# A change to a kernel

A Trainium2 kernel in raw Bass. Each change is traced through the code before it is run; then its result is given, and at the end why.

## The inputs

From the reference program:

~~~python
D_MODEL = 1024
BATCH = 1
SEQ = 1024
DEPTH = 1
D_MIX = D_MODEL
D_ATTN = D_MIX // 2
D_POOL = D_MIX - D_ATTN
HEAD_DIM = 64
N_Q_HEADS = D_ATTN // HEAD_DIM
N_KV_HEADS = 2
Q_PER_KV = N_Q_HEADS // N_KV_HEADS
D_KV = N_KV_HEADS * HEAD_DIM
WINDOW = 128
BLOCK = 128
N_BUCKETS = 32
MAX_DISTANCE = 128
POOL_WINDOWS = (2, 4, 8, 16)
N_POOL_GROUPS = len(POOL_WINDOWS)
POOL_GROUP = D_POOL // N_POOL_GROUPS
D_IN = 2 * D_ATTN + 2 * D_KV + 2 * D_POOL
EPS = 1e-6
NEG = -1e30
CHUNK = 64
N_PREV_CHUNKS = 8
BAND_CHUNKS = N_PREV_CHUNKS + 1
N_HEADS = 16
D_ATTN_2 = N_HEADS * HEAD_DIM
D_CONV = D_MODEL
CONV_WIDTH = 3
MAX_REL = 256
D_FF = 4 * D_MODEL
N_BRANCHES = 2
NEG_INF = -1e30
_drawn_inputs = setup_inputs
def setup_inputs(seed=0):
    out = dict(first_inputs(seed))
    for name, value in second_inputs(seed + 1).items():
        if name != "x":
            out[name + "_2"] = value
    return out
def setup_inputs(seed=0):
    import zlib
    import numpy as np
    out = dict(_drawn_inputs(seed))
    spreads = {}
    factors = {'attn_sink': 8.0,
     'q_norm_g_2': 8.0,
     'k_norm_g_2': 8.0,
     'rel_bias_2': 3.345,
     'conv_b_2': 7.381,
     'b_gate_2': 8.0}
    for name, (base, spread) in spreads.items():
        noise = np.random.default_rng([zlib.crc32(name.encode()), seed]).standard_normal(out[name].shape)
        drawn = base * np.exp(spread * noise) if base else spread * noise
        out[name] = __import__('jax').numpy.asarray(drawn.astype(out[name].dtype))
    for name, factor in factors.items():
        out[name] = (out[name] * factor).astype(out[name].dtype)
    return out
~~~

## The kernel

This version passes the check below. Parts that the changes do not touch are left out, as marked.

~~~python
import concourse.bass as bass
from concourse import mybir
from contextlib import ExitStack
import numpy as np
P = 128
T = 1024
NT = T // P
D = 1024
KB = D // P
CW = 256
HD = 64
EPS = 1e-6
# ... lines 13 to 19 left out
    def __init__(self, eng, sem, base=0):
        self.eng, self.sem, self.base, self.n = eng, sem, base, 0
# ... lines 22 to 27 left out
class Tally:
    def __init__(self, sem, base=0):
        self.sem, self.base = sem, base
    def at(self, n):
        return self.sem, self.base + n
def program(nc, io, out):
    ctx = ExitStack()
    with ctx:
        def sb(stack, name, shape, dt=F32):
            return stack.enter_context(nc.sbuf_tensor(name, shape, dt))
        def sem(name):
            return ctx.enter_context(nc.semaphore(name))
        def dram(name, shape):
            return nc.dram_tensor(name, shape, F32, kind="Internal").ap()
# ... lines 42 to 44 left out
        qkv2 = dram("qkv2_tm", (T, 3072))
        feat2 = dram("feat2_fm", (5120, T))
        bcx2, gate2 = feat2[0:3072, :], feat2[3072:5120, :]
        ext1 = dram("ext1", (8, P, 512))
        ext2 = dram("ext2", (16, P, 768))
        spare_x = dram("spare_x", (2, P, 4, 512))
# ... lines 51 to 54 left out
        w_raw = sb(ctx, "w_raw", [P, KB, CW])
        w_hi = [sb(ctx, f"w_hi{s}", [P, KB, CW], F32R) for s in range(2)] + [None]
        w_lo = [sb(ctx, f"w_lo{s}", [P, KB, CW], F32R) for s in range(2)] + [None]
# ... lines 58 to 61 left out
        ps = ctx.enter_context(nc.psum_tensor("ps", [P, 8, 512], F32))
        segs = []
        def seg(w, row0, col0, count, wide=0):
            start = segs[-1][1] if segs else 0
            segs.append((start, start + count, w, row0, col0, wide))
            return start
        seg(io["w_in"], 0, 0, 7)
# ... lines 69 to 75 stand in the diff
        W_OUT2 = seg(io["w_out_2"], 0, 0, 4, wide=2)
        W_MLP = []
        for g in range(8):
            W_MLP.append((seg(io["w_up_2"], 0, 512 * g, 2), seg(io["w_down_2"], 512 * g, 0, 2, wide=1)))
        N_CHUNKS = segs[-1][1]
        raw_in = sem("raw_in")
        hi_done = sem("hi_done")
        split_done = sem("split_done")
        def halved(tile):
            return tile[:, :, :].rearrange("p (k a) n -> p k (a n)", a=2)
        def slot_of(n):
            if n in (W_OUT1 + 2, W_OUT2 + 2):
                return 2
            if n in (W_OUT1 + 3, W_OUT2 + 3):
                return slot_of(n - 3)
            return (n + (W_V2 <= n < W_OUT2 + 2)) % 2
        def load_weights(sp, first, last):
            for s0, s1, w, row0, col0, wide in segs:
                lo, hi = max(s0, first), min(s1, last)
                halves = wide == 2
                wv = [w[row0 + h * 512:row0 + h * 512 + (D // 2 if wide else D), :].rearrange("(k p) n -> p k n", p=P)
                      for h in range(2 if halves else 1)]
                def one(n, c):
                    if not (isinstance(n, int) and n == 0):
                        sp.wait_ge(split_done, n)
                    if wide:
                        h, col = (c % 2, c // 2) if halves else (0, c)
                        sp.dma_start(halved(w_raw), wv[h][:, :, col0 + 512 * col:col0 + 512 * (col + 1)]).then_inc(raw_in, 16)
                    else:
                        sp.dma_start(w_raw[:, :, :], wv[0][:, :, bass.ds(c * CW + col0, CW)]).then_inc(raw_in, 16)
                if hi - lo > 2 and lo > 0 and not wide:
                    with sp.Fori(0, hi - lo) as i:
                        one(i + lo, i + (lo - s0))
                else:
                    for n in range(lo, hi):
                        one(n, n - s0)
        def pieces(slot, high_ready):
            for k in range(0, KB, 2):
                hi = nc.gpsimd.tensor_tensor(w_hi[slot][:, k:k + 2, :], w_raw[:, k:k + 2, :],
                                             zero[:, 0:1].unsqueeze(2).to_broadcast([P, 2, CW]), ALU.add)
            hi.then_inc(hi_done, 1)
            high_ready()
            for k in range(0, KB, 2):
                lo = nc.gpsimd.tensor_tensor(w_lo[slot][:, k:k + 2, :], w_raw[:, k:k + 2, :],
                                             w_hi[slot][:, k:k + 2, :].bitcast(F32), ALU.subtract)
            lo.then_inc(split_done, 1)
        def split_weights(pool, first, last, start, used, rolled=True):
# ... lines 123 to 145 left out
        def three_passes(out_of, lhs_hi, lhs_lo, rhs_hi, rhs_lo, outs, first, final):
            last = None
            for n, (lhs, rhs) in enumerate(((lhs_hi, rhs_hi), (lhs_hi, rhs_lo), (lhs_lo, rhs_hi))):
                for o in outs:
                    last = nc.tensor.matmul(out_of(o), lhs, rhs(o), start=first and n == 0, stop=final and n == 2)
            return last
# ... lines 152 to 179 left out
        ev_fm = sem("ev_fm")
        fm_units = [0]
        def fm_unit(pe, n, slot, fb, u, psl, ready=None, freed=None):
# ... lines 183 to 200 left out
                                    lambda _: a_lo[:, k, h * 512:(h + 1) * 512], (0,), k == 0, k == KB - 1)
            return last
# ... lines 203 to 209 stand in the diff
            slots = 4
            opened = 6
            with ExitStack() as mem:
                phase_turn()
                yconv = sb(mem, "yconv", [P, KB, T])
                stage = sb(mem, "stage_g", [P, 2, T])
# ... lines 216 to 242 left out
                def _(pe):
                    def unit(w, done, ready=None, release=False):
                        n, slot, psl = start + w // 2, slot_of(start + w // 2), (w + 2) % 4
                        if w % 2 == 0:
                            pe.wait_ge(split_done, n + 1)
                        for k in range(KB):
# ... lines 249 to 251 left out
                            last = three_passes(lambda h: ps[:, 2 * psl + h, :], w_hi[slot][:, k, cols], w_lo[slot][:, k, cols],
                                                lambda h: a_hi[:, k, h * 512:(h + 1) * 512],
                                                lambda h: a_lo[:, k, h * 512:(h + 1) * 512], (0, 1), k == 0, k == KB - 1)
# ... lines 255 to 272 stand in the diff
                    pe.wait_ge(ev_fm, u0 + 19)
                    for k in range(KB // 2):
# ... lines 275 to 279 left out
                def _(act):
                    for ready in feat_stored:
                        act.wait_ge(*ready)
                    act.dma_start(cw[:, :, :], io["conv_w_2"]).then_inc(c_par, 16)
                    act.dma_start(cb[:, :], io["conv_b_2"]).then_inc(c_par, 16)
                    act.dma_start(gb[:, :], io["b_gate_2"]).then_inc(b_in, 16)
                    def conv_load(f):
                        if f >= 2:
                            act.wait_ge(c_done, f - 1)
                        for n in range(3):
                            act.dma_start(cin[n][:, f % 2, :], bcx2[n * D + f * P:n * D + (f + 1) * P, :]
                                          ).then_inc(c_in[f % 2], 16)
# ... lines 292 to 299 stand in the diff
                        if w >= 2:
# ... lines 301 to 307 stand in the diff
                        elif source:
                            act.wait_ge(mm_fm, u0 + 8 * source)
                        else:
                            act.wait_ge(mm_gate, GATES)
                        if source == 1:
                            act.wait_ge(c_done, k + 1)
                        if source == 2:
                            act.wait_ge(added, k + 1)
                        nc.scalar.activation(a_hi[:, k, :], row(source, k), ACT.Copy).then_inc(n_hi.sem, 1)
                    conv_load(0)
# ... lines 318 to 338 stand in the diff
                            for k in range(KB):
                                high(v // 8 + 1, k)
                @block.vector
                def _(dve):
                    link = Chain(dve, c_self)
                    def conv(f):
                        s, acc = f % 2, yconv[:, f, :]
                        dve.wait_ge(c_in[s], (f // 2 + 1) * 48)
                        link(nc.vector.tensor_tensor(cu[:, 2:T + 2], cin[1][:, s, :], cin[2][:, s, :], ALU.mult))
                        link(nc.vector.tensor_scalar(acc, cu[:, 0:T], cw[:, 0, f:f + 1], cb[:, f:f + 1], ALU.mult, ALU.add))
                        for j in (1, 2):
                            link(nc.vector.scalar_tensor_tensor(acc, cu[:, j:T + j], cw[:, j, f:f + 1], acc, ALU.mult, ALU.add))
                        nc.vector.tensor_tensor(acc, acc, cin[0][:, s, :], ALU.mult).then_inc(c_done, 1)
                    def low(source, k):
                        dve.wait_ge(n_hi.sem, hi0 + 8 * source + k + 1)
                        nc.vector.tensor_tensor(a_lo[:, k, :], row(source, k), a_hi[:, k, :].bitcast(F32),
# ... lines 355 to 365 stand in the diff
                                low(1, k)
# ... lines 367 to 370 left out
                        dve.wait_ge(mm_fm, u0 + v + 1)
                        if v < 8:
                            nc.vector.tensor_tensor(res[:, v, :], both_banks(v % 4), gt[:, v % slots, :],
                                                    ALU.mult).then_inc(ev_fm, 1)
                        else:
                            if v > 8:
                                dve.wait_ge(added, v - 8)
# ... lines 378 to 385 stand in the diff
            return opened, (ev_fm, u0 + 20)
# ... lines 387 to 394 left out
        def wide_unit(t, bank, slot, h):
            high, low = halved(w_hi[slot]), halved(w_lo[slot])
# ... lines 397 to 405 left out
        def phase_first():
            WIN, LEFT = 3 * P, 4
# ... lines 408 to 427 left out
            def place(n):
                return n // 16, n % 16 // 2, n % 2
# ... lines 430 to 951 left out
                again[f"bias_in{n}"] = (s_, 64)
# ... lines 953 to 959 stand in the diff
            return Tally(*again.pop(name))
        def phase_mix():
            windows = (2, 4, 8, 16)
            order = (3, 2, 1, 0)
            opened = 6
# ... lines 965 to 1450 left out
        def phase_qkv(stored, spare_stored):
            V = W_V2 + 2
            ORDER = ("m5", "m2", "m4", "m3", "m1", "m7", "m6")
            COPIED = {"m5": ((0, 0, -1.0), (1, 0, 1.0)), "m2": ((0, 1, 1.0), (1, 1, -1.0))}
            ADDED = {"m4": ((0, 0), (0, 1)), "m3": ((1, 0), (1, 1)), "m1": ((0, 0), (1, 1)), "m7": ((0, 0),), "m6": ((1, 1),)}
            WHOLE = {"m4": (0, 1), "m3": (1, 0), "m7": (0, 0), "m6": (1, 1)}
            DONE_ORDER = tuple(WHOLE.values())
# ... lines 1458 to 1463 stand in the diff
                op_l = sb(mem, "qkv_op_lo", [P, 3, 4, 512], F32R)
                raw = sb(mem, "qkv_raw", [P, 3, 4, 512])
                spare = sb(mem, "qkv_spare", [P, 4, 512])
                hst = sb(mem, "qkv_head_stat", [P, 6, 32])
                ra, rb, rc, rd = halved(w_raw), raw[:, 0, :, :], raw[:, 1, :, :], raw[:, 2, :, :]
                raw_of = {"m5": rb, "m2": rc, "m4": rd, "m3": ra, "m1": rd, "m7": rb, "m6": rc}
                a_load, b_load, c_load, d_load = (reused(f"raw_part{n}") for n in range(4))
                v_mid, v_mm, v_out = sem("qkv_v_mid"), sem("qkv_v_mm"), sem("qkv_v_out")
                v_store = [reused(n) for n in ("kv_mm", "kf_in", "kt", "v_hi")]
                x_sum, o_hi, o_lo = reused("normed"), reused("turned_x"), reused("x_hi")
                w_sum, high_w, low_w = reused("x_lo"), reused("v_lo"), reused("qhi")
# ... lines 1475 to 1481 stand in the diff
                    if p in ("m1", "m6", "m7"):
                        n = ("m1", "m6", "m7").index(p)
                        return op_h[:, n, :, :], op_l[:, n, :, :]
                    ks = slice(0, 4) if p in ("m2", "m3") else slice(4, 8)
                    toks = slice(0, 512) if p in ("m2", "m4") else slice(512, T)
                    return a_hi[:, ks, toks], a_lo[:, ks, toks]
                SUM_ORDER = ("m7", "m6", "m4", "m3", "m1")
                SPLIT_ORDER = ("m7", "m6", "m1", "m4", "m3")
                def part_tile(p, t):
                    toks = slice(t * P, (t + 1) * P)
                    return {"m7": rc[:, :, toks], "m6": rd[:, :, toks], "m1": turned_row(t, 0), "m4": turned_row(t, 4),
# ... lines 1493 to 1505 stand in the diff
                def copied_to(s, t):
                    return 8 * (s // 7) + 4 * (s % 7) + t + 1
                @block.sync
                def _(sp):
                    def rows_of(u, i, j):
                        return io["w_in_2"][i * 512:(i + 1) * 512, u * D + j * 512:u * D + (j + 1) * 512].rearrange("(k p) n -> p k n", p=P)
                    def store_quarter(u, c):
                        sp.wait_ge(*q_normed.at(4 * u + DONE_ORDER.index(c) + 1))
                        r, h = c
                        sp.dma_start(qkv2[r * 512:(r + 1) * 512, u * D + h * 512:u * D + (h + 1) * 512].rearrange("(t p) n -> p t n", p=P),
                                     quarter(r, h)).then_inc(store_q[c].sem, 16)
                    sp.wait_ge(*stored)
                    sp.dma_start(rb, rows_of(0, 1, 0)).then_inc(b_load.sem, 16)
                    sp.wait_ge(split_done, V + 2)
                    sp.dma_start(ra, rows_of(0, 0, 0)).then_inc(a_load.sem, 16)
                    sp.wait_ge(*o_lo.at(parts_done("m7")))
# ... lines 1522 to 1527 stand in the diff
                        sp.wait_ge(*w_sum.at(sums_to(s0 + 4)))
# ... lines 1529 to 1570 stand in the diff
                    for t in range(NT):
                        pe.wait_ge(ev_tm, 8 + 2 * (t + 1))
                        last = wide_unit(t, t, slot_of(V), 0)
                    last.then_inc(v_mid, 1)
                    pe.wait_ge(split_done, V + 2)
                    for t in range(NT):
                        wide_unit(t, t, slot_of(V + 1), 1).then_inc(v_mm, 1)
                    for s in range(NS):
                        p = ORDER[s % 7]
                        pe.wait_ge(*low_w.at(s + 1))
# ... lines 1581 to 1587 stand in the diff
                            elif ORDER[(s - 2) % 7] in COPIED:
                                pe.wait_ge(*copied.at(copied_to(s - 2, t)))
                            else:
                                pe.wait_ge(*added.at(added_to(s - 2, t)))
                            toks = slice(t * P, (t + 1) * P)
                            for k in range(4):
# ... lines 1594 to 1600 stand in the diff
                        for t in range(4):
# ... lines 1602 to 1618 stand in the diff
                            last = nc.scalar.activation(quarter(r, c)[:, t, :], ps[:, 4 * (s % 2) + t, :], ACT.Copy, scale=sign)
                        last.then_inc(copied.sem, 1)
                    def squares(s):
                        u, c = s // 7, WHOLE[ORDER[s % 7]]
                        act.wait_ge(*added.at(added_to(s, 3)))
                        nc.scalar.activation(spare[:, :, :], quarter(*c), ACT.Square).then_inc(q_sq.sem, 1)
                        act.wait_ge(*q_red.at(4 * u + DONE_ORDER.index(c) + 1))
                        nc.scalar.activation(hst[:, 1, :], hst[:, 0, :], ACT.Sqrt, scale=1.0 / HD, bias=eps_t[:, :]).then_inc(q_root.sem, 1)
# ... lines 1627 to 1641 left out
                    act.wait_ge(*o_lo.at(parts_done("m3")))
                    for s in range(NS):
                        p = ORDER[s % 7]
                        if p in COPIED:
                            if s >= 7:
                                for r, c, _ in COPIED[p]:
# ... lines 1648 to 1655 stand in the diff
                            for slot in v_store:
# ... lines 1657 to 1667 stand in the diff
                    def parts(p):
# ... lines 1669 to 1675 left out
                    def part_low(p):
                        for t in range(4):
                            dve.wait_ge(*o_hi.at(parts_done(p) - 3 + t))
                            high, low = (side[:, :, t * P:(t + 1) * P] for side in operand(p))
# ... lines 1680 to 1693 stand in the diff
                            dve.wait_ge(*w_sum.at(sums_to(s) - 1))
# ... lines 1695 to 1700 stand in the diff
                        dve.wait_ge(*copied.at(8 * (u + 1)))
                        if i > 2:
                            dve.wait_ge(*added.at(added_to(s - 1, t)))
                        for r, c in ADDED[ORDER[i]]:
                            rows = quarter(r, c)[:, t, :]
                            last = nc.vector.tensor_tensor(rows, rows, ps[:, 4 * (s % 2) + t, :], ALU.add)
                        last.then_inc(added.sem, 1)
# ... lines 1708 to 1738 left out
                    part_low("m3")
                    for s in range(NS):
                        p = ORDER[s % 7]
# ... lines 1742 to 1760 stand in the diff
            STEPS = 16
# ... lines 1762 to 1810 left out
                def pieces(nk):
                    return [(0, 0, nk * P)] if nk < 5 else [(0, 0, 320), (1, 320, 640)]
# ... lines 1813 to 2125 left out
        def up_quarter(side, p, last=False):
# ... lines 2127 to 2143 left out
        def up_tile(p, fb, last=False):
# ... lines 2145 to 2285 left out
                        last = up_tile("m2", fb)
# ... lines 2287 to 2292 left out
                        last = up_tile("m4", fb)
# ... lines 2294 to 2387 left out
        def phase_mlp():
            GROUPS, DOWN_GROUPS = 8, 2
            C11, C12, C21, C22 = range(4)
            COPIES = (("m2", C21, 1.0), ("m2", C22, -1.0), ("m4", C11, 1.0), ("m5", C12, 1.0))
            UP_ADDS = (("m4", C21, ALU.add), ("m5", C11, ALU.subtract), ("m3", C12, ALU.add), ("m3", C22, ALU.add),
                       ("m1", C11, ALU.add), ("m1", C22, ALU.add), ("m6", C22, ALU.add), ("m7", C11, ALU.add))
            DONE = ((C21, 1), (C12, 3), (C22, 7), (C11, 8))
# ... lines 2395 to 2836 left out
                            part_sums(i, ("m5", "m2", "m1"), tile)
# ... lines 2838 to 2892 left out
        with nc.Block() as block:
            phase_first()
            opened, last_of_mix = phase_mix()
# ... lines 2896 to 2904 stand in the diff
            phase_norm_last(opened, banks_read)
# ... lines 2906 to 2931 left out
        left, right = w // 2, w - 1 - w // 2
# ... lines 2933 to 2941 left out
    arrays, io = {}, {}
# ... lines 2943 to 2945 left out
        io[name] = nc.dram_tensor(f"in_{name}_dram", a.shape, _mybir.dt.from_np(a.dtype), kind="ExternalInput").ap()
# ... lines 2947 to 2963 left out
~~~

## The check

Each version is built for the chip and then run in the instruction-level simulator with its race detector on. The run must end, and the outputs must be finite and agree with the reference within bounds. A version can fail by a data race, a semaphore race, a deadlock, NaN or inf, wrong values, a read of memory that it has not written, or a refusal by the build. The simulator fills memory that was never written with NaN and refuses most reads of bytes that still belong to an earlier tile.

## Change 1, to the kernel above

~~~diff
--- before.py
+++ after.py
@@ -69,7 +69,8 @@
         W_U1 = seg(io["w_in"], 0, 1792, 2)
         W_OUT1 = seg(io["w_out"], 0, 0, 4, wide=2)
         W_V2 = seg(io["w_in_2"], 0, 2048, 4, wide=2)
-        W_BCX2 = seg(io["w_in_2"], 0, 3072, 12)
+        BCX_GROUPS = 1
+        W_BCX2 = seg(io["w_in_2"], 0, 3072 + 512 * BCX_GROUPS, 12 - 2 * BCX_GROUPS)
         W_GATE = seg(io["w_gate_2"], 0, 0, 8)
         W_AP = seg(io["w_attn_proj_2"], 0, 0, 4)
         seg(io["w_conv_proj_2"], 0, 0, 4)
@@ -203,7 +204,7 @@
         def both_banks(q):
             return ps[:, 2 * q:2 * q + 2, :].rearrange("p b n -> p (b n)")
         def phase_merge(start, feat_stored, banks_read):
-            GATES = 6
+            GATES = 2 * (W_AP - start)
             u0 = fm_units[0]
             fm_units[0] += 16
             hi0, lo0 = n_hi.base, n_lo.base
@@ -255,18 +256,19 @@
                             if release and k < KB - 1:
                                 last.then_inc(freed, 1)
                         last.then_inc(done, 1)
-                    for w in range(GATES):
-                        if w >= 4:
-                            pe.wait_ge(ev_gate, w - 3)
-                        else:
+                    def free_banks(w):
+                        if w < 4:
                             for read in banks_read[w]:
                                 pe.wait_ge(*read)
+                        elif w < GATES + 4:
+                            pe.wait_ge(ev_gate, w - 3)
+                        else:
+                            pe.wait_ge(ev_fm, u0 + w - GATES + 1)
+                    for w in range(GATES):
+                        free_banks(w)
                         unit(w, mm_gate, None, w == GATES - 1)
                     for v in range(16):
-                        if v < 4:
-                            pe.wait_ge(ev_gate, v + 3)
-                        else:
-                            pe.wait_ge(ev_fm, u0 + v + 1)
+                        free_banks(GATES + v)
                         unit(GATES + v, mm_fm, lo0 + v if v % 8 == 0 else None, v % 8 == 7)
                     high, low = halved(w_hi[slot_of(W_OUT2)]), halved(w_lo[slot_of(W_OUT2)])
                     pe.wait_ge(split_done, W_OUT2 + 1)
@@ -292,8 +294,8 @@
                     def load_gate(v):
                         if v >= slots:
                             act.wait_ge(ev_fm, u0 + v - slots + 5)
-                        if v >= 10:
-                            act.wait_ge(st_gate[v % 2], 16 * ((v - 10) // 2 + 1))
+                        if v >= 16 - GATES:
+                            act.wait_ge(st_gate[v % 2], 16 * ((v - 16 + GATES) // 2 + 1))
                         act.dma_start(gt[:, v % slots, :], gate2[v * P:(v + 1) * P, :]).then_inc(g_in[v % 2], 16)
                     def gate_out(w):
                         act.wait_ge(mm_gate, w + 1)
@@ -301,7 +303,7 @@
                             act.wait_ge(st_gate[w % 2], 16 * (w // 2))
                         nc.scalar.activation(stage[:, w % 2, :], both_banks((w + 2) % 4), ACT.Copy).then_inc(ev_gate, 1)
                         act.wait_ge(ev_gate, w + 1)
-                        act.dma_start(gate2[(10 + w) * P:(11 + w) * P, :], stage[:, w % 2, :]).then_inc(st_gate[w % 2], 16)
+                        act.dma_start(gate2[(16 - GATES + w) * P:(17 - GATES + w) * P, :], stage[:, w % 2, :]).then_inc(st_gate[w % 2], 16)
                     def high(source, k):
                         if k < KB - 1:
                             act.wait_ge(freed, source * (KB - 1) + k + 1)
@@ -318,21 +320,18 @@
                     conv_load(1)
                     for w in range(GATES - 1):
                         gate_out(w)
-                        if w < 4:
-                            conv_load(w + 2)
                     load_gate(0)
                     load_gate(1)
                     for k in range(KB):
                         high(0, k)
                     gate_out(GATES - 1)
-                    conv_load(6)
                     act.wait_ge(b_in, 16)
                     for v in range(16):
                         act.wait_ge(g_in[v % 2], (v // 2 + 1) * 16)
                         nc.scalar.activation(gt[:, v % slots, :], gt[:, v % slots, :], ACT.Sigmoid,
                                              bias=gb[:, v:v + 1]).then_inc(gated, 1)
-                        if v == 1:
-                            conv_load(7)
+                        if v < 6:
+                            conv_load(v + 2)
                         if v + 2 < 16:
                             load_gate(v + 2)
                         if v % 8 == 7:
@@ -355,11 +354,9 @@
                                                 ALU.subtract).then_inc(n_lo.sem, 1)
                     link(nc.vector.memset(cu[:, 0:2], 0.0))
                     dve.wait_ge(c_par, 32)
-                    for f in range(6):
-                        conv(f)
+                    conv(0)
                     for k in range(KB):
                         low(0, k)
-                    conv(6)
                     for v in range(16):
                         if v == 7:
                             for k in range(KB):
@@ -378,8 +375,8 @@
                             nc.vector.tensor_tensor(tmp, both_banks(v % 4), gt[:, v % slots, :], ALU.mult).then_inc(ev_fm, 1)
                             dve.wait_ge(ev_fm, u0 + v + 5)
                             nc.vector.tensor_tensor(res[:, v - 8, :], res[:, v - 8, :], tmp, ALU.add).then_inc(added, 1)
-                        if v == 2:
-                            conv(7)
+                        if v < 7:
+                            conv(v + 1)
                     low(2, KB - 1)
             n_hi.base += 3 * KB
             n_lo.base += 3 * KB
@@ -953,7 +950,8 @@
             again.update(tab_in=(tab_in, 48), gain_in=(gain_in, 16), sink_in=(sink_in, 16), normed=(normed, NT + 1),
                          turned_x=(turned_x, NT + 1), x_hi=(x_hi, NT + 1), x_lo=(x_lo, NT + 1), kv_mm=(kv_mm, NT),
                          kf_in=(kf_in, NT), kt=(kt, NT), v_hi=(v_hi, NT), v_lo=(v_lo, NT), qhi=(qhi, 8), qlo=(qlo, 8),
-                         khi=(khi, 2), klo=(klo, 2), scored=(scored, STEPS), maxed=(maxed, STEPS), exped=(exped, STEPS),
+                         khi=(khi, 2), klo=(klo, 2), mm_g=(mm_g, len(fills)), g_out=(g_out, 16), squared=(squared, NT), rooted=(rooted, NT),
+                         hi_part=(hi_part, 3), lo_part=(lo_part, 3), made=(made, 4), e_done=(e_done, 6), scored=(scored, STEPS), maxed=(maxed, STEPS), exped=(exped, STEPS),
                          scaled=(scaled, STEPS), turned=(turned, STEPS), pthi=(pthi, STEPS), ptlo=(ptlo, STEPS),
                          valued=(valued, STEPS // 2), o_half=(o_half, STEPS // 2), o_done=(o_done, STEPS // 2))
         def reused(name):
@@ -1458,6 +1456,9 @@
             SUMMED = ("m5", "m2", "m1", "m7", "m6")
             UNITS = 2
             NS = 7 * UNITS
+            NG = BCX_GROUPS
+            NP = NS + 7 * NG
+            G_LAST = NS + 7 * (NG - 1)
             with ExitStack() as mem:
                 phase_turn()
                 op_h = sb(mem, "qkv_op_hi", [P, 3, 4, 512], F32R)
@@ -1475,7 +1476,10 @@
                 mm_q, copied, added = reused("scored"), reused("maxed"), reused("exped")
                 q_sq, q_red, q_root, q_self, q_normed = (reused(n) for n in ("scaled", "turned", "pthi", "ptlo", "valued"))
                 store_q = {c: reused(n) for c, n in zip(DONE_ORDER, ("o_half", "o_done", "khi", "klo"))}
-                spare_in, plain_hi, plain_lo = reused("qlo"), sem("qkv_plain_hi"), sem("qkv_plain_lo")
+                spare_in, plain_hi, plain_lo = reused("qlo"), reused("hi_part"), reused("lo_part")
+                mm_b, b_copied, b_added = reused("mm_g"), reused("g_out"), reused("squared")
+                left_in, right_in = reused("rooted"), reused("made")
+                b_store = [reused("e_done"), Tally(sem("qkv_b_store1"))]
                 def quarter(r, c):
                     return res[:, 4 * r:4 * r + 4, 512 * c:512 * (c + 1)]
                 def operand(p):
@@ -1493,13 +1497,39 @@
                             "m3": turned_row(t + 4, 0)}[p]
                 def parts_done(p):
                     return 4 * (SPLIT_ORDER.index(p) + 1)
-                def slot_w(s):
-                    return slot_of(V + s % 2)
-                def wide(side, s):
-                    return halved(side[slot_w(s)])
+                def place(s):
+                    g, i = (s - NS) // 7, (s - NS) % 7
+                    return i if i < 4 else i - 4 if g < NG - 1 else (2, 3, 2)[i - 4]
+                def bank_pair(s):
+                    g, i = (s - NS) // 7, (s - NS) % 7
+                    return i if i < 4 else i - 4 if g < NG - 1 else (0, 1, 0)[i - 4]
+                def user_before(s, where):
+                    return max((n for n in range(NS, s) if where(n) == where(s)), default=None)
+                def weight(side, s):
+                    if s < NS:
+                        return halved(side[slot_of(V + s % 2)])
+                    return side[slot_of(V + place(s) // 2)][:, 4 * (place(s) % 2):4 * (place(s) % 2) + 4, :]
+                def as_chunk(tile):
+                    return tile.rearrange("p k (a n) -> p (k a) n", a=2)
+                def chunk_pair(g):
+                    return ((w_raw[:, :, :], as_chunk(rd)), (as_chunk(rb), as_chunk(rc)))[(NG - 1 - g) % 2]
+                def raw_weight(s):
+                    p = ORDER[s % 7]
+                    if s < NS:
+                        return raw_of[p]
+                    left, right = chunk_pair((s - NS) // 7)
+                    tile = left if p in ("m5", "m3", "m7") else right
+                    return tile[:, 0:4, :] if p in ("m3", "m2", "m6") else tile[:, 4:8, :]
+                def acc(g, r):
+                    return quarter(*(((0, 1), (1, 0)), ((0, 0), (1, 1)))[g % 2][r])
+                def added_b(s):
+                    g, i = (s - NS) // 7, (s - NS) % 7
+                    return 5 * g + i - 1
                 def sums_to(s):
                     u, i = s // 7, s % 7
                     return 5 * u + sum(p in SUMMED for p in ORDER[:i + 1])
+                def last_of(g, p):
+                    return NS + 7 * g + ORDER.index(p) + 1
                 def added_to(s, t):
                     u, i = s // 7, s % 7
                     return 20 * u + 4 * sum(p in ADDED for p in ORDER[:i]) + t + 1
@@ -1522,6 +1552,22 @@
                     sp.dma_start(rc, rows_of(0, 0, 1)).then_inc(c_load.sem, 16)
                     sp.wait_ge(*o_lo.at(parts_done("m6")))
                     sp.dma_start(rd, rows_of(0, 1, 1)).then_inc(d_load.sem, 16)
+                    def load_group(g, side):
+                        tile, done = ((chunk_pair(g)[0], left_in), (chunk_pair(g)[1], right_in))[side]
+                        c0 = 3072 + 512 * g + CW * side
+                        sp.dma_start(tile, io["w_in_2"][:, c0:c0 + CW].rearrange("(k p) n -> p k n", p=P)).then_inc(done.sem, 16)
+                    def next_loads(n):
+                        if (n < 2) == (NG % 2 == 1):
+                            load_group(0, n % 2)
+                        elif NG > 1:
+                            load_group(1, n % 2)
+                        elif n == 2:
+                            load_first()
+                        else:
+                            sp.dma_start(rc, spare_x[0]).then_inc(spare_in.sem, 16)
+                    def load_first():
+                        c0 = 3072 + 512 * NG
+                        sp.dma_start(as_chunk(rb), io["w_in_2"][:, c0:c0 + CW].rearrange("(k p) n -> p k n", p=P)).then_inc(raw_in, 16)
                     for u in range(UNITS):
                         s0, more = 7 * u, u + 1 < UNITS
                         sp.wait_ge(*low_w.at(s0 + 4))
@@ -1529,42 +1575,72 @@
                         if more:
                             sp.dma_start(ra, rows_of(u + 1, 0, 0)).then_inc(a_load.sem, 16)
                         else:
-                            load_weights(sp, W_BCX2, W_BCX2 + 1)
+                            next_loads(0)
                         store_quarter(u, (0, 1))
                         sp.wait_ge(*low_w.at(s0 + 5))
                         sp.wait_ge(*w_sum.at(sums_to(s0 + 6)))
                         if more:
                             sp.dma_start(rd, rows_of(u + 1, 1, 1)).then_inc(d_load.sem, 16)
                         else:
-                            sp.dma_start(rd, spare_x[0]).then_inc(spare_in.sem, 16)
+                            next_loads(1)
                         sp.wait_ge(*low_w.at(s0 + 6))
                         if more:
                             sp.dma_start(rb, rows_of(u + 1, 1, 0)).then_inc(b_load.sem, 16)
                         else:
-                            sp.wait_ge(*spare_in.at(16))
-                            sp.dma_start(rb, spare_x[1]).then_inc(spare_in.sem, 16)
+                            next_loads(2)
                         store_quarter(u, (1, 0))
+                        sp.wait_ge(*low_w.at(s0 + 7))
                         if more:
-                            sp.wait_ge(*low_w.at(s0 + 7))
                             sp.dma_start(rc, rows_of(u + 1, 0, 1)).then_inc(c_load.sem, 16)
+                        else:
+                            next_loads(3)
                         store_quarter(u, (0, 0))
-                        if not more:
+                        store_quarter(u, (1, 1))
+                    for g in range(NG):
+                        last = g == NG - 1
+                        sp.wait_ge(*low_w.at(last_of(g, "m7")))
+                        if last:
+                            if NG > 1:
+                                sp.wait_ge(*spare_in.at(16))
+                            sp.dma_start(spare[:, :, :], spare_x[1]).then_inc(spare_in.sem, 16)
                             load_weights(sp, W_BCX2 + 1, W_BCX2 + 2)
-                        store_quarter(u, (1, 1))
+                        elif g + 2 < NG:
+                            sp.wait_ge(*left_in.at(16 * (g + 2)))
+                            load_group(g + 2, 0)
+                        else:
+                            load_first()
+                        sp.wait_ge(*low_w.at(last_of(g, "m6")))
+                        if not last and g + 2 < NG:
+                            sp.wait_ge(*right_in.at(16 * (g + 2)))
+                            load_group(g + 2, 1)
+                        elif not last:
+                            sp.dma_start(rc, spare_x[0]).then_inc(spare_in.sem, 16)
+                        for r in range(2):
+                            sp.wait_ge(*b_added.at(5 * g + 4 + r))
+                            rows = feat2[512 * g:512 * (g + 1), 512 * r:512 * (r + 1)].rearrange("(f p) n -> p f n", p=P)
+                            if g:
+                                sp.wait_ge(*b_store[r].at(16 * g))
+                            sp.dma_start(rows, acc(g, r)).then_inc(b_store[r].sem, 16)
                 @block.gpsimd
                 def _(pool):
                     pool.wait_ge(raw_in, (V + 2) * 16)
                     pieces(slot_of(V + 1), lambda: pool.wait_ge(hi_done, V + 2))
-                    for s in range(NS):
+                    for s in range(NP):
                         for half in range(2):
                             pool.wait_ge(*high_w.at(2 * s + half + 1))
-                            for k in (2 * half, 2 * half + 1):
-                                ins = nc.gpsimd.tensor_tensor(wide(w_lo, s)[:, k, :], raw_of[ORDER[s % 7]][:, k, :],
-                                                              wide(w_hi, s)[:, k, :].bitcast(F32), ALU.subtract)
+                            for ks in ((2 * half, 2 * half + 1) if s < NS else (2 * half,)):
+                                at = slice(ks, ks + (1 if s < NS else 2))
+                                ins = nc.gpsimd.tensor_tensor(weight(w_lo, s)[:, at, :], raw_weight(s)[:, at, :],
+                                                              weight(w_hi, s)[:, at, :].bitcast(F32), ALU.subtract)
                         ins.then_inc(low_w.sem, 1)
-                    pool.wait_ge(raw_in, (W_BCX2 + 1) * 16)
-                    pool.wait_ge(*mm_q.at(4 * (NS - 1)))
-                    pieces(slot_of(W_BCX2), lambda: pool.wait_ge(hi_done, W_BCX2 + 1))
+                        if s in (G_LAST + 4, G_LAST + 5):
+                            if s == G_LAST + 4:
+                                pool.wait_ge(hi_done, W_BCX2 + 1)
+                            for k in ((0, 2) if s == G_LAST + 4 else (4, 6)):
+                                ins = nc.gpsimd.tensor_tensor(w_lo[slot_of(W_BCX2)][:, k:k + 2, :], as_chunk(rb)[:, k:k + 2, :],
+                                                              w_hi[slot_of(W_BCX2)][:, k:k + 2, :].bitcast(F32), ALU.subtract)
+                            if s == G_LAST + 5:
+                                ins.then_inc(split_done, 1)
                 @block.tensor
                 def _(pe):
                     pe.wait_ge(split_done, V + 1)
@@ -1581,7 +1657,7 @@
                         if s < 7 and p in SPLIT_ORDER:
                             pe.wait_ge(*o_lo.at(parts_done(p)))
                         high, low = operand(p)
-                        wh, wl = wide(w_hi, s), wide(w_lo, s)
+                        wh, wl = weight(w_hi, s), weight(w_lo, s)
                         for t in range(4):
                             if s < 2:
                                 pe.wait_ge(v_out, 4 * s + t + 1)
@@ -1594,7 +1670,24 @@
                                 last = three_passes(lambda _: ps[:, 4 * (s % 2) + t, :], high[:, k, toks], low[:, k, toks],
                                                     lambda _: wh[:, k, :], lambda _: wl[:, k, :], (0,), k == 0, k == 3)
                             last.then_inc(mm_q.sem, 1)
-                    pe.wait_ge(plain_lo, 2)
+                    for s in range(NS, NP):
+                        p, before = ORDER[s % 7], user_before(s, bank_pair)
+                        pe.wait_ge(*low_w.at(s + 1))
+                        if before is None:
+                            pe.wait_ge(*added.at(added_to(NS - 2 + bank_pair(s) // 2, 1 + 2 * (bank_pair(s) % 2))))
+                        elif ORDER[before % 7] in COPIED:
+                            pe.wait_ge(*b_copied.at(2 * ((before - NS) // 7) + before % 7 + 1))
+                        else:
+                            pe.wait_ge(*b_added.at(added_b(before)))
+                        high, low = operand(p)
+                        wh, wl = weight(w_hi, s), weight(w_lo, s)
+                        for fb in range(2):
+                            cols = slice(fb * P, (fb + 1) * P)
+                            for k in range(4):
+                                last = three_passes(lambda _: ps[:, 2 * bank_pair(s) + fb, :], wh[:, k, cols], wl[:, k, cols],
+                                                    lambda _: high[:, k, :], lambda _: low[:, k, :], (0,), k == 0, k == 3)
+                        last.then_inc(mm_b.sem, 1)
+                    pe.wait_ge(*plain_lo.at(2))
                 @block.scalar
                 def _(act):
                     def part_high(p):
@@ -1602,17 +1695,35 @@
                             act.wait_ge(*x_sum.at(4 * SUM_ORDER.index(p) + t + 1))
                             nc.scalar.activation(operand(p)[0][:, :, t * P:(t + 1) * P], part_tile(p, t), ACT.Copy).then_inc(o_hi.sem, 1)
                     def weight_high(s):
-                        p = ORDER[s % 7]
-                        if s >= 2:
+                        p, u = ORDER[s % 7], s // 7
+                        if 2 <= s < NS:
                             act.wait_ge(*mm_q.at(4 * (s - 1)))
+                        elif s >= NS:
+                            before = user_before(s, place)
+                            if before is None:
+                                act.wait_ge(*mm_q.at(4 * (NS - 1 + place(s) // 2)))
+                            else:
+                                act.wait_ge(*mm_b.at(before - NS + 1))
                         if p in SUMMED:
                             act.wait_ge(*w_sum.at(sums_to(s)))
                         elif p == "m3":
-                            act.wait_ge(*a_load.at(16 * (s // 7 + 1)))
-                        else:
-                            act.wait_ge(*d_load.at(16 * (s // 7 + 1)))
+                            act.wait_ge(*(a_load.at(16 * (u + 1)) if s < NS else left_in.at(16 * (u - 1))))
+                        else:
+                            act.wait_ge(*(d_load.at(16 * (u + 1)) if s < NS else right_in.at(16 * (u - 1))))
                         for k in (0, 2):
-                            nc.scalar.activation(wide(w_hi, s)[:, k:k + 2, :], raw_of[p][:, k:k + 2, :], ACT.Copy).then_inc(high_w.sem, 1)
+                            nc.scalar.activation(weight(w_hi, s)[:, k:k + 2, :], raw_weight(s)[:, k:k + 2, :], ACT.Copy).then_inc(high_w.sem, 1)
+                    def copy_group(s):
+                        act.wait_ge(*mm_b.at(s - NS + 1))
+                        for r, c, sign in COPIED[ORDER[s % 7]]:
+                            last = nc.scalar.activation(acc((s - NS) // 7, r)[:, 2 * c:2 * c + 2, :],
+                                                        ps[:, 2 * bank_pair(s):2 * bank_pair(s) + 2, :], ACT.Copy, scale=sign)
+                        last.then_inc(b_copied.sem, 1)
+                    def first_high():
+                        act.wait_ge(*mm_b.at(G_LAST - NS + 2))
+                        act.wait_ge(raw_in, (W_BCX2 + 1) * 16)
+                        for k in (0, 4):
+                            last = nc.scalar.activation(w_hi[slot_of(W_BCX2)][:, k:k + 4, :], as_chunk(rb)[:, k:k + 4, :], ACT.Copy)
+                        last.then_inc(hi_done, 1)
                     def copy_tile(s, t):
                         act.wait_ge(*mm_q.at(4 * s + t + 1))
                         for r, c, sign in COPIED[ORDER[s % 7]]:
@@ -1648,8 +1759,7 @@
                                     act.wait_ge(*store_q[r, c].at(16))
                             for t in range(3):
                                 copy_tile(s, t)
-                        if s + 2 < NS:
-                            weight_high(s + 2)
+                        weight_high(s + 2)
                         if p in COPIED:
                             copy_tile(s, 3)
                         if s == 1:
@@ -1657,11 +1767,25 @@
                                 act.wait_ge(*slot.at(32))
                         if p in WHOLE:
                             squares(s)
-                        if s == NS - 2:
-                            act.wait_ge(*mm_q.at(4 * (NS - 3)))
+                    for s in range(NS, NP):
+                        p, g = ORDER[s % 7], (s - NS) // 7
+                        if p == "m5":
+                            for r in range(2):
+                                if g < 2:
+                                    act.wait_ge(*store_q[(((0, 1), (1, 0)), ((0, 0), (1, 1)))[g][r]].at(32))
+                                else:
+                                    act.wait_ge(*b_store[r].at(16 * (g - 1)))
+                        if p in COPIED:
+                            copy_group(s)
+                        if s + 2 < NP:
+                            weight_high(s + 2)
+                        if s == G_LAST + 1:
+                            first_high()
+                        if s == G_LAST + 4:
+                            act.wait_ge(*mm_b.at(G_LAST - NS + 4))
                             for n, q in enumerate(("m4", "m3")):
                                 act.wait_ge(*spare_in.at(16 * (n + 1)))
-                                nc.scalar.activation(operand(q)[0], (rd, rb)[n], ACT.Copy).then_inc(plain_hi, 1)
+                                nc.scalar.activation(operand(q)[0], (rc, spare[:, :, :])[n], ACT.Copy).then_inc(plain_hi.sem, 1)
                 @block.vector
                 def _(dve):
                     link = Chain(dve, q_self.sem, q_self.base)
@@ -1680,14 +1804,19 @@
                             nc.vector.tensor_tensor(low, part_tile(p, t), high.bitcast(F32), ALU.subtract).then_inc(o_lo.sem, 1)
                     def weight_sum(s):
                         p, u = ORDER[s % 7], s // 7
-                        a, b, op = {"m5": (rb, ra, ALU.add), "m2": (rc, rd, ALU.add), "m1": (rd, ra, ALU.add),
-                                    "m7": (rb, rd, ALU.subtract), "m6": (rc, rd, ALU.subtract)}[p]
-                        if p == "m5":
+                        other, op = {"m5": ("m3", ALU.add), "m2": ("m4", ALU.add), "m1": ("m3", ALU.add),
+                                     "m7": ("m1", ALU.subtract), "m6": ("m1", ALU.subtract)}[p]
+                        a, b = raw_weight(s), raw_weight(7 * u + ORDER.index(other))
+                        if p == "m5" and s < NS:
                             dve.wait_ge(*a_load.at(16 * (u + 1)))
                             dve.wait_ge(*b_load.at(16 * (u + 1)))
-                        elif p == "m2":
+                        elif p == "m2" and s < NS:
                             dve.wait_ge(*c_load.at(16 * (u + 1)))
                             dve.wait_ge(*d_load.at(16 * (u + 1)))
+                        elif p == "m5":
+                            dve.wait_ge(*left_in.at(16 * (u - 1)))
+                        elif p == "m2":
+                            dve.wait_ge(*right_in.at(16 * (u - 1)))
                         elif p == "m1":
                             dve.wait_ge(*low_w.at(7 * u + 3))
                         else:
@@ -1695,6 +1824,16 @@
                         for k in (0, 2):
                             last = nc.vector.tensor_tensor(a[:, k:k + 2, :], a[:, k:k + 2, :], b[:, k:k + 2, :], op)
                         last.then_inc(w_sum.sem, 1)
+                    def add_group(s):
+                        dve.wait_ge(*mm_b.at(s - NS + 1))
+                        g = (s - NS) // 7
+                        dve.wait_ge(*b_copied.at(2 * (g + 1)))
+                        if s % 7 > 2:
+                            dve.wait_ge(*b_added.at(added_b(s) - 1))
+                        for r, c in ADDED[ORDER[s % 7]]:
+                            rows = acc(g, r)[:, 2 * c:2 * c + 2, :]
+                            last = nc.vector.tensor_tensor(rows, rows, ps[:, 2 * bank_pair(s):2 * bank_pair(s) + 2, :], ALU.add)
+                        last.then_inc(b_added.sem, 1)
                     def add_tile(s, t):
                         dve.wait_ge(*mm_q.at(4 * s + t + 1))
                         u, i = s // 7, s % 7
@@ -1742,19 +1881,23 @@
                         if p in ADDED:
                             for t in range(4):
                                 add_tile(s, t)
-                        ahead = {1: 3, 2: 3, 3: 3, 5: 2, 6: 2}.get(s % 7)
-                        if ahead is not None and s + ahead < NS:
-                            weight_sum(s + ahead)
+                        if 1 <= s % 7 <= 5:
+                            weight_sum(s + 3)
                         if p in WHOLE:
                             norm_heads(s)
-                        if s == NS - 2:
+                    for s in range(NS, NP):
+                        if ORDER[s % 7] in ADDED:
+                            add_group(s)
+                        if 1 <= s % 7 <= 5 and s + 3 < NP:
+                            weight_sum(s + 3)
+                        if s == G_LAST + 4:
                             for n, q in enumerate(("m4", "m3")):
-                                dve.wait_ge(plain_hi, n + 1)
-                                nc.vector.tensor_tensor(operand(q)[1], (rd, rb)[n], operand(q)[0].bitcast(F32),
-                                                        ALU.subtract).then_inc(plain_lo, 1)
-            return ([added.at(added_to(NS - 1, 1)), added.at(added_to(NS - 1, 2))],
+                                dve.wait_ge(*plain_hi.at(n + 1))
+                                nc.vector.tensor_tensor(operand(q)[1], (rc, spare[:, :, :])[n], operand(q)[0].bitcast(F32),
+                                                        ALU.subtract).then_inc(plain_lo.sem, 1)
+            return ([b_added.at(5 * (NG - 1) + 1), b_added.at(5 * (NG - 1) + 2)],
                     [*((v.at(32)) for v in v_store), store_q[0, 0].at(32), store_q[1, 0].at(32)],
-                    [store_q[0, 1].at(32), store_q[1, 1].at(32)])
+                    [store_q[0, 1].at(32), store_q[1, 1].at(32), b_store[0].at(16 * NG), b_store[1].at(16 * NG)])
         def phase_attention(pairs, src, q_col, k_col, v_col, back, ext, norm_gains, w_start, dst, banks_read, ready_first, ready_rest):
             nslot = back + 2
             wmax = (back + 1) * P
@@ -2896,9 +3039,9 @@
             o_mem.close()
             stored2, spare_stored = phase_norm("n2", W_OUT1, opened, x_in, io["norm1_g_2"], io["post_norm_g"], x1, qkv2, 2048, *last_of_mix)
             banks_read, ready_first, ready_rest = phase_qkv(stored2, spare_stored)
-            feat_stored, banks_read = phase_attention(8, qkv2, 0, 1024, 2048, 4, ext2, (io["q_norm_g_2"], io["k_norm_g_2"]), W_BCX2, feat2,
+            feat_stored, banks_read = phase_attention(8, qkv2, 0, 1024, 2048, 4, ext2, (io["q_norm_g_2"], io["k_norm_g_2"]), W_BCX2, feat2[512 * BCX_GROUPS:, :],
                             banks_read, ready_first, ready_rest)
-            opened, banks_read = phase_merge(W_GATE + 5, feat_stored, banks_read)
+            opened, banks_read = phase_merge(W_GATE + 5 + 2 * BCX_GROUPS, feat_stored, banks_read)
             u_mem = ctx.enter_context(ExitStack())
             raw_b = sb(u_mem, "mlp_raw_b", [P, KB // 2, 512])
             raw_c = sb(u_mem, "mlp_raw_c", [P, KB // 2, 512])
~~~

### Trace

1. Hunks in order.
   - Segments: `BCX_GROUPS = 1`; `W_BCX2` starts at column 3584 with 10 chunks instead of 12, so every later segment index falls by 2.
   - Merge: `GATES = 2 * (W_AP - start)`, a `free_banks` helper, gate rows from `16 - GATES`, and moved conv loads and convs.
   - `again.update`: seven more reusable semaphores.
   - qkv: the constants NG, NP, G_LAST; `hi_part`/`lo_part` for plain; `mm_b`, `b_copied`, `b_added`, `left_in`, `right_in`, `b_store`; placing helpers; new loads; a gpsimd tail; group matmuls on TensorE; ScalarE and VectorE group work; a new return.
   - Call sites: `feat2[512:, :]` and `phase_merge(W_GATE + 7, ...)`.

2. Segment arithmetic. Before, chunk `W_V2 + 4` was the first of 12 and `W_GATE` = `W_BCX2 + 12`. Now `W_GATE` = `W_BCX2 + 10`, and start `W_GATE + 7` equals the old `W_GATE + 5`, since `W_GATE` fell by the removed 2. Attention therefore covers `W_BCX2` to `W_GATE + 7`, 17 chunks as before (12 + 5). Its output has 34 units of 128 rows: rows 512 to 4863 of feat2, that is 2560 bcx rows and 14 gate rows-of-128. `W_AP - start` = 1, so GATES = 2, and merge writes gate rows 14 and 15. The parity in `slot_of` shifts by an even 2, so slots agree. The count closes.

3. Merge banks. Start-relative chunk `w // 2` is 0 for w 0..1, then 1.. for the sixteen v units. Does every bank get a guard? `free_banks(w)` for w = 0..3 waits for `banks_read[w]`; w = 2, 3 are v = 0, 1. For w = 4, 5 (GATES + 4 = 6): `ev_gate` ≥ 1, 2. w = 4 uses psl (4+2)%4 = 2, last used by w = 0, whose evacuation gives `ev_gate` 1. For w = 6 (v = 4): `ev_fm` u0 + 5; psl is 0, used by w = 2 = v 0. Here v 0 and 1 are in banks `(w+2)%4` = 0 and 1, and `both_banks(v % 4)` agrees. What does the base of `ev_fm` mean? The old code waited u0 + v + 1 for v = 4, which is u0 + 5 for v 0's evacuation; `load_gate` similarly uses u0 + v - slots + 5. So v 0 ends at u0 + 5 and the four extra belong elsewhere in the numbering: `mm_fm` u0 + v + 1 is distinct. New: w - GATES + 1 = 5. Equal. This closes.

4. Merge ScalarE order. Can conv loads stall? `conv_load(f)` waits `c_done` ≥ f - 1. At v = 0 ScalarE does `conv_load(2)`, needing `c_done` 1; VectorE runs `conv(0)` before `low(0, k)`. At v = 1, `conv_load(3)` needs `c_done` 2, from `conv(1)`, which follows v = 0's evacuation on VectorE; that needs `gated` 1 and `mm_fm`, both earlier. At v = 5, `conv_load(7)` needs `c_done` 6, from `conv(5)` after v = 4. Sigmoid 4 was issued before it. `load_gate(6)` at v = 4 needs `ev_fm` u0 + 7, v = 2's evacuation; fine. At v = 7, `high(1, k)` waits `c_done` k + 1 up to 8, and `conv(7)` follows v = 6; VectorE at v = 7 runs `low(1, k)`. `conv(7)` needs `c_in` from `conv_load(7)`, issued at v = 5. No cycle.
   ScalarE before that: `gate_out(0)`, `load_gate(0)`, `load_gate(1)`, `high(0, k)`, `gate_out(1)`. `high(0, k)` waits `freed`, released by unit w = GATES - 1 = 1, whose own wait is `banks_read[1]` only. `high(0, ...)` needs `source 0` → `mm_gate` GATES for k = 7. Closed. `load_gate(14)` waits `st_gate[0]` 16 and `load_gate(15)` `st_gate[1]` 16: one store each. Closed.
   Rows 0 to 511 of feat2 (f 0..3 of the first third) come from qkv; the group stores enter through the third list `ready_rest`. That list is waited in attention; its use is left out, but the same list carried the q stores.

5. `banks_read` has four entries indexed by psl (w + 2) % 4; v = 0, 1 now use entries 2 and 3 for banks 0 and 1, as old w = 2, 3 did. Closed.

6. Reused semaphores. `again` gives (sem, final count) from the first attention phase: `mm_g` len(fills), `g_out` 16, `squared` NT, `rooted` NT, `hi_part` 3, `lo_part` 3, `made` 4, `e_done` 6. These bases rest on omitted lines. Does mixing DMA increments of 16 with old compute counts matter? Each base is added by `Tally.at`, and the existing `a_load` pattern does the same. `b_store[1]` is a plain `Tally` over a new semaphore; two new plain ones went and one came. The definitions of the sources and their counts are in left-out lines.

7. Weight places, NS = 14, NP = 21, G_LAST = 14. NG - 1 = 0, so g = 0 is last: `place` = 0,1,2,3,2,3,2 and `bank_pair` = 0,1,2,3,0,1,0. Place 0/1 lies in slot of V, 2/3 in slot of V+1, four k-rows each of 256 columns. `weight_high(14)` runs in ScalarE's s = 12: waits `mm_q` 4·13 = 52, that is s = 12's matmuls (slot V, even s). `weight_high(15)`, same 52 wait (place 1). Places 2, 3 wait 56. Right. s = 18 place 2: before 16, `mm_b` 3. s = 19: before 17, `mm_b` 4. s = 20: before 18, `mm_b` 5. Closed.

8. PSUM. s = 14 bank pair 0 (banks 0, 1) waits `added_to(12, 1)`; `s = 12` used banks 0-3, tile 1 evacuated. Pair 1: tile 3 of s 12. Pair 2, 3: s = 13, banks 4-5, 6-7, tiles 1, 3. s = 18 pair 0: before = 14, m5 copied: `b_copied` 1. s = 19 pair 1: before 15 m2: `b_copied` 2. s = 20: before 18, m1: `added_b(18)` = 3. b_added counts: m4 i=2 →1, m3→2, m1→3, m7→4, m6→5. Good.
   The return gives `b_added` 1 and 2 (m4, m3) for attention. Those free pairs 2 and 3, banks 4-7. Pair 1 is last used by m7 and pair 0 by m6. The old list pointed to tiles 1 and 2 of s = 13, banks 5 and 6, also within 4-7, so attention's opening units use banks in that half and later ones are ordered by other omitted waits.

9. Raw buffers. `chunk_pair(0)` index (NG-1-0)%2 = 0: left `w_raw`, right `as_chunk(rd)`. `as_chunk(tile)` on [P,4,512]: "p k (a n) -> p (k a) n" gives [P,8,256], contiguous. `next_loads`: n = 0: True == True, `load_group(0, 0)` into `w_raw`; after `low_w` s0+4 and `w_sum(s0+6)`. `w_raw` as ra: users m5 (sum), m3, m1 sum. The sums to s0 + 6 cover only m7; `ra` is read by m3 low (s0+4) and by m1's sum. Closed. n = 1: rd, after `low_w` s0+5 and m6's sum read; closed. n = 2: `NG > 1` false, n == 2: `load_first` into rb after `low_w` s0+6 (m7). n = 3: spare_x[0] into rc after `low_w` s0+7 (m6).
   `raw_weight`: left for m5, m3, m7; m3 is 0:4, m5 and m7 4:8; right for m2 0:4, m4 4:8, m1 4:8, m6 0:4. Strassen pairing: m5 = k4:8 left + k0:4 left; unit version rb=(1,0), ra=(0,0). c=(0,1), rd=(1,1): right 0:4 and 4:8. Matches. m1 = rd + ra → right 4:8 += left 0:4. m7 = rb − m1 with rb = m5 sum; m6 = rc − m1. Same algebra.

10. Does `weight_sum` order hold? VectorE s%7 = 1..5 sums s+3: s = 1→4 (m1), 2→5 (m7), 3→6 (m6), 4→7 (m5 next), 5→8 (m2 next). Initial 0 and 1 are in the left-out head. m5 of unit 1 waits `a_load`/`b_load`. For rb reload: sp waits `low_w` 6 then loads. VectorE at s = 4 in unit 0 waits that load while add_tile(5, ...) lies behind. Does `low_w` 6 (s = 5) depend on VectorE beyond s = 4? `weight_high(5)` is issued in ScalarE's s = 3 and needs `mm_q` 16 (s = 3), on TensorE needing `added` tiles of s = 1/0 and copies. Fine. However sp issues `store_quarter(u, (0,1))` earlier: it waits `q_normed` for (0,1), index 0 of DONE_ORDER, WHOLE of m4, s = 2; VectorE's norm of s = 2 precedes. Then rb is issued before `store_quarter(u, (1, 0))` (s = 3). Fine.
   For s = 5: weight_sum(8) waits `c_load` and `d_load`. c load is issued after `store_quarter(u, (1,0))` and `low_w` s0+7 (s = 6). `weight_high(6)` is in ScalarE's s = 4 and waits `mm_q` 20. ScalarE s = 3 has `squares`, waiting VectorE `q_red` of s = 3. All precede VectorE's s = 5 sum. Closed.
   Tail: s = 11 sums 14, waiting `left_in` 16; load issued after `low_w` 11 and m7's sum (13th, done at s = 9). s = 12 sums 15, waiting `right_in`: issued after `store_quarter(1, (0,1))` (norm at s = 9) and `low_w` 12, m6 sum. Closed.

11. Gpsimd. At s = G_LAST+4 = 18, after `low_w` 19 it waits `hi_done`, from ScalarE `first_high` after s = 15, waiting `mm_b` 3 and `raw_in` W_BCX2+1. Slot of W_BCX2: W_BCX2 = V + 2; parity equals V, holding places 0/1. These are used by s = 14, 15 only, `mm_b` 2 or above. Is `mm_b` G_LAST-NS+2 = 2: enough. `w_lo` writes there follow. `raw_in` count for W_V2 chunk: gpsimd waits (V+2)*16 earlier, then load_first makes +1. Closed. `hi_done` by gpsimd on V+2 earlier, then ScalarE +1: same semaphore, sequential.
   `load_weights(sp, W_BCX2 + 1, W_BCX2 + 2)` waits `split_done` W_BCX2 + 1, given at s = 19, into `w_raw` while left raw is used by m7 (s = 19, waited). m6's raw is `rd`, sum partner m1 also rd. Closed. sp then waits `low_w` 21, and stores after `b_added` 4, 5.

12. Does the group's accumulator overwrite unstored data? `acc(0, r)` = quarters (0,1) and (1,0); ScalarE waits `store_q` 32 for both at m5. (0,1) r=0 gets tokens 0-511 and (1,0) tokens 512-1023 with [P,4,512] by fb = 2c + fb. `operand` toks: m4/m2 first half. In the transposed product, C quadrant (r, c): r is tokens, c columns; same as unit mapping. Final: (0,0) done by m7, `b_added` 4; (0,1) by m4; (1,1) by m6, (1,0) by m3. Row r = 0 stored at 4, r = 1 at 5. Closed.
   TensorE operand `high[:, k, :]`: 512 tokens, stationary 128 columns of [P,128]; output 512 fp32, one bank. Legal.

13. Plain operands. m4 and m3 use `a_hi` parts [4:8, 0:512] and [0:4, 512:]. They are rewritten at s = 18 after `mm_b` 4, which covers m3 (s = 17). ScalarE reads rc (spare_x[0]) and `spare`, whose squares reads must be done: sp loads `spare` after `low_w` 20; VectorE's `q_red` read of s = 13 is ordered before b_added work. `spare_in` 16 then 32: could the two DMAs' increments mix on one semaphore? sp issues spare_x[0] at next_loads(3) and, `if NG > 1`, waits for `spare_in` 16 before issuing the second. NG = 1, so this wait is skipped. The old code had `sp.wait_ge(*spare_in.at(16))` between them. Between them now: store_quarter waits for (0,0), (1,1), and `low_w` 20 (s = 19). Does `low_w` 20 imply spare_x[0] landed? `low_w` 20 needs high_w of s = 19, issued by ScalarE in s = 17, before ScalarE's `spare_in` wait in s = 18. Nothing waits on `spare_in` 16 before the second issue.

14. The Trainium skill's DMA page says two DMAs in flight sharing one semaphore let a wait for the first be met by the second's engine increments. Here ScalarE's wait at base + 16 can be met by a mixture of both loads, and rc may not have landed. ScalarE reads `(rc, spare)[n]` after exactly that wait at n = 0. Could some other wait cover spare_x[0]? `left_in`, `right_in` and `raw_in` belong to other transfers, and issue order on sp is not completion order. The wait that ordered them was present and is now conditional on NG > 1, false for this version.

15. Forecast. Slots, banks, places, raw reloads and merge counts close. The one open fault is the `spare_in` pair: two unordered increments on one semaphore with a wait at the intermediate value. It exists on every schedule structurally, and the race detector is likely to report the semaphore race as the second load is issued. The remaining doubt is whether the checker flags it when the first DMA has long finished in time.

Verdict before the run: it fails with a semaphore race (chance of passing: 22 in 100).

### Result

The version failed with a semaphore race.

~~~text
SemaphoreRace: Activation (I-6737) waits for semaphore $166 qlo_1 >= 24, which can be met by SP (I-5195) (incremented it to 24) and also by SP (I-5201) (incremented it to 40): on hardware the wait may pass after either.
~~~

## Trying a fix

Steps 13 and 14 found it: ScalarE's wait for `spare_in.at(16)` is the message's `qlo_1 >= 24`, base 8 plus 16. SP's I-5195 and I-5201 are the loads of `spare_x[0]` and `spare_x[1]`, unordered because `if NG > 1:` skips the wait between them.

~~~diff
--- before.py
+++ after.py
@@ -1601,6 +1601,5 @@
                         sp.wait_ge(*low_w.at(last_of(g, "m7")))
                         if last:
-                            if NG > 1:
-                                sp.wait_ge(*spare_in.at(16))
+                            sp.wait_ge(*spare_in.at(16))
                             sp.dma_start(spare[:, :, :], spare_x[1]).then_inc(spare_in.sem, 16)
                             load_weights(sp, W_BCX2 + 1, W_BCX2 + 2)
~~~

The second load is now issued only after the first has raised `qlo_1` to 24, so the increment to 40 is ordered after the counted ones. No cycle arises: `next_loads(3)` issues the first load earlier on SP, and it needs nothing later. No count or space changes. The remaining risk is a fault the first one hid, such as attention's reuse of banks 0 to 3 or a reused semaphore's base in left-out lines. Chance of passing: 77 in 100.

The patched version passed the check.

The run confirms the cause, and the patched version passed the simulator's check but was not run on a chip. The patch cures the fault: `spare_x[1]` is issued only once `spare_x[0]` has landed. It gives up the overlap of these two loads, which the kernel before the change did not have either, and the rest of the change stays. The pass also clears, under this check, the forecast's two risks from left-out lines.

## Why change 1 failed

An increment that a wait does not count is safe when it is ordered after the wait, or after the increments which the wait counted. That is how the check judges it. The Trainium skill's DMA page gives the reason: two DMAs in flight on one semaphore can fill an intermediate count with engine increments of either. Before change 1 an unconditional wait stood between the two loads. On a chip `rc` could be read before it has fully landed, so harm is possible, though the work that stands between the two issues makes it unlikely; this was not run on a chip.

The trace in hindsight. The forecast was right. Steps 13 and 14 decided it by the wait that NG = 1 leaves out.

False: step 1, "seven more reusable semaphores": eight (step 6 lists eight). Step 5, "indexed by psl (w + 2) % 4": the code reads `banks_read[w]`. Step 9, "`low_w` s0+4 and `w_sum(s0+6)`": the first load waits `sums_to(s0 + 4)`, m1's sum, the last sum that reads `ra`; and `sums_to(s0 + 6)` counts all five sums, not "only m7". Step 10, "`added` tiles of s = 1/0": s = 0 and 1 (m5, m2) are copied tiles, so those waits are on `copied`; "m7's sum (13th, done at s = 9)": m1's sum, s = 11, count 8, issued at s = 8. Step 11, "waiting `mm_b` 3": 2, as that step later says.

Steps 4, 6 and 8 leaned on left-out lines. Step 15's doubt whether the checker flags it is settled: it does. The patched version bears out the other closings under the check only.

To carry over. When a wait between two DMAs on one semaphore is put under a condition such as `if NG > 1`, evaluate the condition for the built constants. Then check whether any consumer waits for the intermediate count, and whether anything else orders the second increment after that wait or after the first DMA's completion.
